# A change to a kernel

A Trainium2 kernel in raw Bass for eight cores. Each change is traced through the code before it is run; then its result is given, and at the end why.

## The inputs

From the reference program:

~~~python
D_MODEL = 1024
BATCH = 1
SEQ = 512
DEPTH = 1
CHUNK = 64
Q_BLOCK = 128
HEAD_DIM = 64
N_HEADS_FOX = D_MODEL // (2 * HEAD_DIM)
N_HEADS_DIFF = D_MODEL // (2 * HEAD_DIM)
FOX_WIDTH = N_HEADS_FOX * HEAD_DIM
DIFF_WIDTH = N_HEADS_DIFF * HEAD_DIM
MIX_WIDTH = FOX_WIDTH + DIFF_WIDTH
DIFF_HALF = HEAD_DIM // 2
IN_PROJ_WIDTH = 3 * FOX_WIDTH + N_HEADS_FOX + 3 * DIFF_WIDTH
REL_BUCKETS = 32
REL_MAX_DIST = 128
PLE_DIM = 256
PEER_HEADS = 8
PEER_N_KEYS = 128
PEER_N_EXPERTS = PEER_N_KEYS * PEER_N_KEYS
PEER_KEY_DIM = 256
PEER_TOPK = 16
PEER_TOKEN_BLOCK = 128
EPS = 1e-6
NEG_INF = -1e30
kernel_name = "fox_diffattn_peer_hybrid_layer"
_drawn_inputs = setup_inputs
def setup_inputs(seed: int = 0) -> dict:
    key = jax.random.key(seed)
    ks = jax.random.split(key, 32)
    nrm = lambda k, shape, scale: jax.random.normal(k, shape, jnp.float32) * scale
    gain = lambda k, shape: 1.0 + 0.1 * jax.random.normal(k, shape, jnp.float32)
    return {
        "x": nrm(ks[0], (BATCH, SEQ, D_MODEL), 1.0),
        "p": nrm(ks[1], (DEPTH, BATCH, SEQ, PLE_DIM), 1.0),
        "mix_norm": gain(ks[2], (DEPTH, D_MODEL)),
        "w_in": nrm(ks[3], (DEPTH, D_MODEL, IN_PROJ_WIDTH), D_MODEL ** -0.5),
        "b_f": 3.0 + 0.5 * jax.random.normal(ks[4], (DEPTH, N_HEADS_FOX), jnp.float32),
        "fox_q_gain": gain(ks[5], (DEPTH, HEAD_DIM)),
        "fox_k_gain": gain(ks[6], (DEPTH, HEAD_DIM)),
        "diff_q_gain": gain(ks[7], (DEPTH, DIFF_HALF)),
        "diff_k_gain": gain(ks[8], (DEPTH, DIFF_HALF)),
        "lambda_q1": nrm(ks[9], (DEPTH, DIFF_HALF), 0.1),
        "lambda_k1": nrm(ks[10], (DEPTH, DIFF_HALF), 0.1),
        "lambda_q2": nrm(ks[11], (DEPTH, DIFF_HALF), 0.1),
        "lambda_k2": nrm(ks[12], (DEPTH, DIFF_HALF), 0.1),
        "diff_sub_gain": gain(ks[13], (DEPTH, HEAD_DIM)),
        "rel_bias_table": nrm(ks[14], (REL_BUCKETS, N_HEADS_DIFF), 0.5),
        "w_out": nrm(ks[15], (DEPTH, MIX_WIDTH, D_MODEL), MIX_WIDTH ** -0.5),
        "peer_norm": gain(ks[16], (DEPTH, D_MODEL)),
        "peer_w_query": nrm(ks[17], (DEPTH, D_MODEL, PEER_HEADS * PEER_KEY_DIM), D_MODEL ** -0.5),
        "peer_sub_keys": nrm(ks[18], (DEPTH, PEER_HEADS, 2, PEER_N_KEYS, PEER_KEY_DIM // 2),
                             (PEER_KEY_DIM // 2) ** -0.5),
        "peer_expert_in": nrm(ks[19], (DEPTH, PEER_N_EXPERTS, D_MODEL), D_MODEL ** -0.5),
        "peer_expert_out": nrm(ks[20], (DEPTH, PEER_N_EXPERTS, D_MODEL), 0.5),
        "ple_norm": gain(ks[21], (DEPTH, D_MODEL)),
        "ple_w_gate": nrm(ks[22], (DEPTH, D_MODEL, D_MODEL), D_MODEL ** -0.5),
        "ple_w_proj": nrm(ks[23], (DEPTH, PLE_DIM, D_MODEL), PLE_DIM ** -0.5),
    }
def setup_inputs(seed=0):
    import zlib
    import numpy as np
    out = dict(_drawn_inputs(seed))
    spreads = {}
    factors = {'lambda_q2': 3.573, 'ple_norm': 3.442}
    for name, (base, spread) in spreads.items():
        noise = np.random.default_rng([zlib.crc32(name.encode()), seed]).standard_normal(out[name].shape)
        drawn = base * np.exp(spread * noise) if base else spread * noise
        out[name] = __import__('jax').numpy.asarray(drawn.astype(out[name].dtype))
    for name, factor in factors.items():
        out[name] = (out[name] * factor).astype(out[name].dtype)
    return out
~~~

## The kernel

This version passes the check below. Parts that the changes do not touch are left out, as marked.

~~~python
from contextlib import ExitStack
import numpy as np
import concourse.bass as bass
from concourse import mybir
ALU = mybir.AluOpType
ACT = mybir.ActivationFunctionType
AX_X = mybir.AxisListType.X
F32 = mybir.dt.float32
F32R = mybir.dt.float32r
U32 = mybir.dt.uint32
CORES = 8
P = 128
SEQ = 512
D = 1024
OWN = SEQ // CORES
# ... lines 16 to 21 left out
TILES = SEQ // P
CHUNKS = D // P
HEAD = 64
HALF = HEAD // 2
HEADS = 8
PAIRS = HEADS // 2
# ... lines 28 to 39 left out
STEPS = HEADS // 2
# ... lines 41 to 47 left out
EPS = 1e-6
# ... lines 49 to 52 left out
K_UNIT = TILES
VD_UNIT = TILES + 2 * PAIRS
# ... lines 55 to 59 left out
LOW_AT = 32
# ... lines 61 to 64 left out
def layer(nc, x_t, x, x_own_t, x_own, consts, own_masks, rows8, cols, peer_rows, lambdas, b_f, bucket_hot, rel_table,
          w_blocks, w_forget, w_q, w_out, w_query, sub_keys, experts, w_gate, w_proj, p_t, out,
          rel_flat):
    with ExitStack() as whole:
        def sem(name):
            return whole.enter_context(nc.semaphore(name))
        at = [(nc.sbuf_base + 31) // 32 * 32]
        def sb(name, shape, dtype=F32):
            size = int(np.prod(shape[1:])) * 4
            t = nc.alloc_sbuf_tensor_at(name, shape, dtype, offset=at[0])
            at[0] += (size + 31) // 32 * 32
            assert at[0] <= nc.sbuf_usable_end, (name, at[0] - nc.sbuf_usable_end)
            return t
        def sb_at(name, shape, offset, end, dtype=F32):
            size = int(np.prod(shape[1:])) * 4
            assert offset + size <= end, (name, offset + size - end)
            return nc.alloc_sbuf_tensor_at(name, shape, dtype, offset=offset)
        banks = whole.enter_context(nc.psum_tensor("banks", [P, 8, 512], F32))
# ... lines 83 to 101 left out
        early_at = at[0]
        w_query0 = sb("w_query0", [P, CHUNKS, 2, 2 * KEY_DIM])
        early_end = at[0]
        fz = sb_at("fz", [HEADS, 6, SEQ], early_at, early_end)
        k_parts = sb_at("k_parts", [P, 2, SEQ], early_at, early_end, F32R)
        q_high = sb_at("q_high", [P, 2, PAIRS, P], early_at + 2 * SEQ * 4, early_end, F32R)
        q_low = sb_at("q_low", [P, PAIRS, P], early_at + 4 * SEQ * 4, early_end, F32R)
        d_mask = sb_at("d_mask", [P, SEQ], early_at + 6 * SEQ * 4, early_end)
        sk_at = at[0]
        sk = sb("sk", [P, ROUNDS, QUARTERS, 2, KEYS])
# ... lines 112 to 117 stand in the diff
        own_forward = sb_at("own_forward", [P, HEADS], sk_at + 2 * SEQ * 4 + P * 8, at[0])
        late_at = at[0]
        nT_hi = sb("nT_hi", [P, CHUNKS, SEQ], F32R)
        nT_lo = sb("nT_lo", [P, CHUNKS, SEQ], F32R)
# ... lines 122 to 125 left out
        near_bias = sb("near_bias", [P, NEAR, HEADS])
# ... lines 127 to 129 left out
        w_f_parts = sb_at("w_f_parts", [P, CHUNKS, P], w_p_at, at[0], F32R)
        gate_at = at[0]
        f_mask = sb("f_mask", [P, SEQ])
        q_hot = sb("q_hot", [P, 2 * PAIRS, P])
        kT = sb("kT", [P, 2, SEQ])
        k_sq_at = at[0]
        k_sq = sb("k_sq", [P, SEQ])
        k_lo = sb_at("k_lo", [P, SEQ], k_sq_at, at[0], F32R)
        k_hi = sb("k_hi", [P, SEQ], F32R)
# ... lines 139 to 144 stand in the diff
        p_sb = sb("p_sb", [P, P_RING, SEQ])
        lam_tmp = sb_at("lam_tmp", [P, 64], p_at, at[0])
        lam_row = sb_at("lam_row", [P, 4 * HALF], p_at + 256, at[0])
        w_f = sb_at("w_f", [P, CHUNKS, HEADS], p_at + 1024, at[0])
        bf = sb_at("bf", [HEADS, 1], p_at + 2048, at[0])
        hot = sb_at("hot", [BUCKETS, REL_COLS], p_at + 2080, at[0])
        table = sb_at("table", [BUCKETS, HEADS], p_at + 2080 + REL_COLS * 4, at[0])
        mean_diag = sb_at("mean_diag", [P, TILES, P], p_at + 3 * SEQ * 4, at[0])
        pT_at = at[0]
        pT = sb("pT", [P, PAIRS, TILES, P])
        q_sq = sb_at("q_sq", [P, 512], pT_at + 2048, at[0])
        q_tok = sb_at("q_tok", [P, 512], pT_at + 4096, at[0])
        n_own = sb_at("n_own", [P, CHUNKS, OWN], pT_at + 6144, at[0])
        q_ms = sb_at("q_ms", [P, 4, 16], pT_at, at[0])
        diag = sb("diag", [P, 2, OWN])
        oT = sb("oT", [P, 2 * PAIRS, OWN])
        o_sq = sb_at("o_sq", [P, PAIRS, OWN], pT_at, at[0])
        wide_at = at[0]
        x_raw = sb("x_raw", [P, CHUNKS, X_AT + SEQ])
        x_sb = sb("x_sb", [P, TILES, D])
        wq_sb = sb_at("wq_sb", [P, CHUNKS, D], wide_at, at[0])
        w_o = sb_at("w_o", [P, CHUNKS, D], wide_at, at[0])
        end = at[0]
        at[0] = late_at
        w_query_late = sb("w_query_late", [P, STEPS - 2, CHUNKS, 2, 2 * KEY_DIM])
        turned_ring = sb_at("turned_ring", [P, 2 * (STEPS - 2), 2 * D], late_at, at[0])
        w_g_late = sb("w_g_late", [P, CHUNKS - EARLY_GATES, D])
# ... lines 172 to 179 left out
        w_query1 = sb("w_query1", [P, CHUNKS, 2, 2 * KEY_DIM])
        query_ring = sb_at("query_ring", [P, 2, 2 * D], at[0] - QUERY_BYTES, at[0])
        w_query_of = [w_query0, w_query1] + [w_query_late[:, k] for k in range(STEPS - 2)]
        w_g_first = sb_at("w_g_first", [P, D], bias_at, w_p_at)
# ... lines 184 to 219 left out
        small_in, x_in = sem("small_in"), [sem(f"x_in{i}") for i in range(TILES)]
# ... lines 221 to 223 left out
        wquery_in = [sem(f"wquery_in{k}") for k in range(STEPS)]
# ... lines 225 to 227 left out
        filled, eps_ready = sem("filled"), sem("eps_ready")
        ones_ready = sem("ones_ready")
        x_sq, x_mean, x_ln, x_ri, own_ri = sem("x_sq"), sem("x_mean"), sem("x_ln"), sem("x_ri"), sem("own_ri")
# ... lines 231 to 237 stand in the diff
        f_done, f_step, c_ready, c_moved = sem("f_done"), sem("f_step"), sem("c_ready"), sem("c_moved")
        f_low = sem("f_low")
# ... lines 240 to 244 left out
        k_squared, k_mean, k_ln, k_inv, k_ready = (sem("k_squared"), sem("k_mean"), sem("k_ln"), sem("k_inv"),
                                                   sem("k_ready"))
        q_parts, k_high_rows, k_low_rows = sem("q_parts"), sem("k_high_rows"), sem("k_low_rows")
        k_low, hot_ready = sem("k_low"), sem("hot_ready")
        s_done, s_far, s_max, s_neg, s_shift = sem("s_done"), sem("s_far"), sem("s_max"), sem("s_neg"), sem("s_shift")
        p_ready, t_inv, diag_ready = sem("p_ready"), sem("t_inv"), sem("diag_ready")
        pT_done, pT_ready, o_done, o_out = sem("pT_done"), sem("pT_ready"), sem("o_done"), sem("o_out")
# ... lines 252 to 268 left out
        QYT_BANK, Y_BANKS, GATE_BANKS, PLE_BANK = 6, (7, 4), (0, 1), 6
        S_BANKS, PT_BANK, PROJ_BANK, MEAN_BANK, O_BANK = (0, 1), 2, 4, 6, 7
# ... lines 271 to 278 stand in the diff
        TURNED_ORDER = (0, 2, 4, 6, 1, 3, 5, 7)
        PICKS_FROM = (0, 1, 8) + tuple(range(TOPK, PICKS, TOPK))
# ... lines 281 to 285 left out
        def tiles_of(n):
            return 1 if n < PAIRS else 2
# ... lines 288 to 292 left out
        def slot_free(engine, b):
            if b < K_BLOCK - 1:
                engine.wait_ge(vf_part, b + 1)
            else:
                engine.wait_ge(proj_done, TILES if b < K_BLOCK else K_UNIT + b - K_BLOCK + 1)
# ... lines 298 to 309 left out
        with nc.Block("layer") as block:
            @block.sync
            def _(sp):
# ... lines 313 to 322 left out
                first_chunks = CHUNKS - RAW_RING * D // (4 * KEY_DIM)
                def load_first_query(first, last):
                    sp.dma_start(w_query0[:, first:last].rearrange("p c s n -> p (c s n)"),
                                 w_query[0][:, first * 4 * KEY_DIM:last * 4 * KEY_DIM]).then_inc(wquery_in[0], 16)
                def load_keys(rnd):
                    half = ROUNDS * QUARTERS * KEYS
                    sp.dma_start(sk[:, rnd].rearrange("p s c n -> p (s c n)"),
                                 sub_keys[:, rnd * half:(rnd + 1) * half]).then_inc(sk_in, 16)
# ... lines 331 to 347 left out
                sp.dma_start(fz[:, 5, :], rows8[:, 0:SEQ]).then_inc(small_in, 16)
                sp.dma_start(bf[:], b_f).then_inc(small_in, 16)
                for i in range(TILES):
                    sp.dma_start(x_sb[:, i, :], x[i * P:(i + 1) * P, :]).then_inc(x_in[i], 16)
                sp.dma_start(n_own[:].rearrange("p c t -> p (c t)"), x_own_t).then_inc(own_in, 16)
                sp.wait_ge(filled, 5)
                for at_row in (0, LOW_AT):
                    sp.dma_start(hot_raw[at_row:at_row + HEADS, :], rows8[:, SEQ:]).then_inc(small_in, 16)
# ... lines 356 to 360 left out
                sp.wait_ge(n_lo, CHUNKS)
# ... lines 362 to 365 left out
                sp.wait_ge(x_sq, TILES)
# ... lines 367 to 372 left out
                for half in range(2):
                    windows = bass.AP(rel_flat.tensor, 0, [[HEADS, OWN], [1, NEAR * HEADS]])
# ... lines 375 to 382 left out
                for b in range(K_BLOCK + 5, BLOCKS):
                    load_block(b)
                    if b < K_BLOCK + 9:
                        load_out_weights(b - K_BLOCK - 5)
                    if b == K_BLOCK + 8:
# ... lines 388 to 408 stand in the diff
                sp.wait_ge(proj_done, UNITS)
                for k in range(2, STEPS):
                    sp.dma_start(w_query_late[:, k - 2].rearrange("p c s n -> p (c s n)"),
                                 w_query[k]).then_inc(wquery_in[k], 16)
# ... lines 413 to 418 left out
            def _(pool):
                nc.gpsimd.memset(w_f_parts[:].bitcast(F32), 0.0).then_inc(filled, 1)
                nc.gpsimd.memset(eps[:], EPS).then_inc(eps_ready, 1)
                nc.gpsimd.memset(ones[:], 1.0).then_inc(ones_ready, 1)
                nc.gpsimd.memset(q_hot[:], 0.0).then_inc(filled, 1)
# ... lines 424 to 431 stand in the diff
                    if b >= SPLIT_RING:
# ... lines 433 to 439 stand in the diff
                                      con[:, MEAN64:MEAN32 + P]).then_inc(hot_ready, 1)
# ... lines 441 to 446 stand in the diff
                    nc.gpsimd.tensor_tensor(k_lo[:], k_sq[:], k_hi[:].bitcast(F32), ALU.subtract).then_inc(k_low, 1)
                    if 1 <= n <= PAIRS:
# ... lines 449 to 457 left out
                for j in range(PICKS):
# ... lines 459 to 462 left out
                    elif j >= FIRST_RING:
# ... lines 464 to 469 left out
                for part, done in enumerate((gathered[(PICKS - 1) % RING], last_out)):
                    nc.gpsimd.indirect_dma_start(out=gathered_rows(PICKS - 1, part * D, (part + 1) * D),
                                                 out_offset=None, in_=experts.rearrange("e (a d) -> (e a) d", a=2),
                                                 in_offset=bass.IndirectOffsetOnAxis(ap=idx_parts[:, part:part + 1],
# ... lines 474 to 479 stand in the diff
                    def product(i, tokens, weight, first, last):
                        return nc.tensor.matmul(banks[:, VF_BANKS[i], :], tokens[:, c, i * P:(i + 1) * P], weight,
# ... lines 482 to 484 left out
                    if c < CHUNKS - 1:
                        for i in range(TILES):
                            product(i, nT_hi, hi, c == 0, False)
                        pe.wait_ge(n_lo, c + 1)
                        for i in range(TILES):
                            product(i, nT_lo, hi, False, False)
                        pe.wait_ge(dve_lo_made, c + 1 if c < 2 else b + 2)
                        for i in range(TILES):
                            t = product(i, nT_hi, lo, False, False)
                        if c % 2:
                            t.then_inc(vf_part, 1)
# ... lines 496 to 498 left out
                    for i in range(TILES):
# ... lines 500 to 502 left out
                def forget_chunk(c):
                    if c == 0:
                        pe.wait_ge(wf_lo, 1)
                    for n in (nT_hi, nT_lo):
                        t = nc.tensor.matmul(banks[:, F_BANK, :], w_f_parts[:, c, :], n[:, c, :],
                                             start=(c == 0 and n is nT_hi), stop=(c == CHUNKS - 1 and n is nT_lo))
                    if c == CHUNKS - 1:
                        t.then_inc(f_done, 1)
                def turn_means():
                    pe.wait_ge(ones_ready, 1)
                    pe.wait_ge(mean_turn, TILES)
                    for i in range(TILES):
                        t = nc.tensor.matmul(banks[:, ROW_BANK, i * P:(i + 1) * P], ones[:], mean_diag[:, i, :],
                                             start=True, stop=True)
                    t.then_inc(mean_rows, 1)
                def wide_chunk(u, c):
                    own = banks[:, PROJ_BANK + u % 2, :]
                    if u < VD_UNIT:
# ... lines 521 to 523 left out
                    if c == 0:
                        if u < K_UNIT + 2:
                            pe.wait_ge(v_out, u - K_UNIT + 1)
                        elif u - 2 < VD_UNIT:
                            pe.wait_ge(k_ready, u - 2 - K_UNIT + 1)
# ... lines 529 to 532 left out
                    first, last = c == 0, c == CHUNKS - 1
                    if u < VD_UNIT:
# ... lines 535 to 537 left out
                    else:
                        i = u % TILES
# ... lines 540 to 545 left out
                def narrow(bank, width, chunks, weight, stationary, n_chunks=CHUNKS, first=0):
                    for c in chunks:
                        for half in range(2):
                            t = nc.tensor.matmul(banks[half * OWN:(half + 1) * OWN, bank, 0:width], stationary(c),
                                                 weight(c, half), start=(c == first), stop=(c == n_chunks - 1))
                    return t
# ... lines 552 to 563 stand in the diff
                    nc.tensor.matmul(banks[:, MEAN_BANK, :], mean, k_lo[:], start=False, stop=True).then_inc(k_mean, 1)
                def pair_scores(n):
                    if n < PAIRS:
# ... lines 567 to 569 left out
                            pe.wait_ge(s_max, n - 1)
                        if n == 0:
                            pe.wait_ge(hot_ready, 2)
# ... lines 573 to 580 stand in the diff
                    m = n - PAIRS
                    for g in range(2):
                        s = slice(g * HEAD, (g + 1) * HEAD)
                        pe.wait_ge(k_low_rows, 2 * m + g + 1)
                        nc.tensor.matmul(banks[:, S_BANKS[g], :], q_high[:, g, m, :], k_parts[:, g, :], start=True,
                                         stop=False)
                        nc.tensor.matmul(banks[:, S_BANKS[g], :], q_low[s, m, :], k_parts[s, g, :], start=False,
                                         stop=True).then_inc(s_done, 1)
                def turn_weights(n):
                    if n >= 2:
                        pe.wait_ge(pT_ready, n - 1)
                    else:
                        pe.wait_ge(v_out, TILES)
                    for g in range(tiles_of(n)):
                        s = score_of(n, g)
                        pe.wait_ge(diag_ready, s + 1)
                        for i in range(TILES):
# ... lines 598 to 605 left out
                def times_values(n, tiles, first, last):
                    m = n % PAIRS
                    at_col = n * OWN
                    for i in tiles:
                        for g in range(2):
                            s = slice(g * OWN, (g + 1) * OWN)
                            t = nc.tensor.matmul(banks[s, O_BANK, at_col:at_col + OWN],
                                                 v_sb[:, i, m * P + g * HEAD:m * P + (g + 1) * HEAD], pT[:, m, i, s],
                                                 start=(first and i == 0), stop=(i == TILES - 1), skip_group_check=True)
                    if last:
                        t.then_inc(o_done, 1)
                def fox_values(n):
                    pe.wait_ge(pT_ready, n + 1)
                    pe.wait_ge(v_out, TILES)
                    if n == 0:
                        pe.wait_ge(q_ready, 6)
                    times_values(n, range(TILES), True, True)
                def diff_values(i):
# ... lines 624 to 630 stand in the diff
                    pe.wait_ge(n_own_ready, 1)
                    pe.wait_ge(own_ri, 1)
# ... lines 633 to 637 left out
                def turn_queries():
# ... lines 639 to 644 left out
                def distances():
                    pe.wait_ge(rel_in, 32)
                    for part in range(REL_COLS // P):
                        t = nc.tensor.matmul(banks[:, REL_BANK, part * HEADS:(part + 1) * HEADS],
                                             hot[:, part * P:(part + 1) * P], table[:], start=True, stop=True)
                    t.then_inc(rel_ps, 1)
                def own_forget():
                    pe.wait_ge(c_ready, 4)
                    nc.tensor.matmul(banks[:, C_BANK, 0:HEADS], own_c[:].rearrange("g a t -> g (a t)"),
                                     con[0:HEADS, IDENT:IDENT + HEADS], start=True, stop=True).then_inc(c_moved, 1)
                    pe.wait_ge(c_moved, 2)
                    nc.tensor.matmul(banks[:, C_BANK, 0:HEADS], con[OWN:P, TURN:TURN + P], own_forward[OWN:P, :],
                                     start=True, stop=True).then_inc(c_moved, 1)
                def own_inverse_rms():
                    pe.wait_ge(con_in, 16)
                    pe.wait_ge(x_ri, 1)
                    nc.tensor.matmul(banks[:, REL_BANK, 0:1], con[OWN:P, TURN:TURN + P], rstd[OWN:P, TILES - 1:TILES],
                                     start=True, stop=True).then_inc(own_ps, 1)
                between = {}
                def after(u, c, step, *args):
                    between.setdefault((u, c), []).append((step, args))
                after(K_UNIT, 1, turn_means)
# ... lines 667 to 684 stand in the diff
                    forget_chunk(c)
                    if c == 1:
                        distances()
                for u in range(K_UNIT, UNITS):
                    for c in range(CHUNKS):
# ... lines 690 to 698 left out
                def project_out(g, chunks):
                    return by_quarters(OUT_BANKS[g], chunks, lambda c, r: w_o[:, c, columns(r)],
                                       lambda c: oT[:, c, g * GROUP:(g + 1) * GROUP], 0, CHUNKS - 1)
# ... lines 702 to 704 left out
                diff_values(TILES - 1)
# ... lines 706 to 730 left out
                                            ident).then_inc(own_turned, 1)
                def own_chunk(g, c):
# ... lines 733 to 739 stand in the diff
                    for j in range(2):
                        pe.wait_ge(own_T, 2 * g + j + 1)
                        t = by_quarters(QY_BANKS[k % 2], range(j, CHUNKS, 2),
                                        lambda c, r: w_query_of[2 * rnd + r // 2][:, c, r % 2, :],
                                        lambda c: own_chunk(g, c), 0, CHUNKS - 1)
# ... lines 745 to 753 left out
                def query_scores(k):
# ... lines 755 to 758 left out
                    elif k == 1:
                        pe.wait_ge(h_ready, 4)
                    for c in range(2):
                        for r in range(QUARTERS):
                            t = nc.tensor.matmul(banks[quarter(r), S_BANKS[k % 2], c * KEYS:(c + 1) * KEYS],
# ... lines 764 to 810 left out
                def gates(g, chunks):
                    pe.wait_ge(wg_in, 48)
                    for c in chunks:
                        pe.wait_ge(own_T, 2 * (GROUPS + g) + c % 2 + 1)
                        t = by_quarters(GATE_BANKS[g], [c], lambda c, r: gate_weights(c)[:, columns(r)],
                                        lambda c: own_chunk(g, c), 0, CHUNKS - 1)
# ... lines 817 to 846 left out
            def _(act):
# ... lines 848 to 861 left out
                for k in range(2):
                    token_high(k)
# ... lines 864 to 870 stand in the diff
                token_high(4)
                high_part(2)
# ... lines 873 to 876 left out
                for i in range(TILES):
# ... lines 878 to 886 left out
                nc.scalar.activation(fz[:, 1, :], banks[0:HEADS, ROW_BANK, :], ACT.Ln).then_inc(row_ri, 1)
# ... lines 888 to 891 left out
                nc.scalar.activation(fz[:, 1, :], fz[:, 0, :], ACT.Abs, bias=bf[:]).then_inc(f_abs, 1)
                act.wait_ge(f_abs, 1)
                nc.scalar.activation(fz[:, 2, :], fz[:, 1, :], ACT.Exp, scale=-1.0).then_inc(f_abs, 1)
                act.wait_ge(f_abs, 2)
                nc.scalar.activation(fz[:, 1, :], fz[:, 2, :], ACT.Ln, bias=1.0).then_inc(f_abs, 1)
# ... lines 897 to 904 left out
                def key_squares(n):
                    act.wait_ge(proj_done, K_UNIT + n + 1)
                    if n:
                        act.wait_ge(k_mean, n)
                    for squares in (k_sq, k_hi):
                        nc.scalar.activation(squares[:], banks[:, PROJ_BANK + n % 2, :], ACT.Square).then_inc(k_squared, 1)
                def key_inverse(n):
                    act.wait_ge(k_mean, n + 1)
                    if n:
                        act.wait_ge(k_ready, n)
                    nc.scalar.activation(k_ri[:], banks[:, MEAN_BANK, :], ACT.Ln).then_inc(k_ln, 1)
                    act.wait_ge(k_ln, n + 1)
                    nc.scalar.activation(k_ri[:], k_ri[:], ACT.Exp, scale=-0.5).then_inc(k_inv, 1)
                def key_high_rows(n):
                    act.wait_ge(k_ready, n + 1)
                    if n > PAIRS:
                        act.wait_ge(s_done, score_of(n))
# ... lines 922 to 924 left out
                def weights(n):
                    for g in range(tiles_of(n)):
                        s = score_of(n, g)
                        act.wait_ge(s_shift, s + 1)
                        nc.scalar.activation(p_sb[:, s % P_RING, :], p_sb[:, s % P_RING, :], ACT.Exp,
                                             bias=shift[:, s:s + 1], accum_out=total[:, s:s + 1]).then_inc(p_ready, 1)
# ... lines 931 to 937 stand in the diff
                    if n < 2 * PAIRS:
# ... lines 939 to 944 stand in the diff
                o_flat = o_sq[:].rearrange("p n t -> p (n t)")
                nc.scalar.activation(o_flat, banks[:, O_BANK, PAIRS * OWN:], ACT.Square).then_inc(sub_sq, 1)
# ... lines 947 to 960 left out
                def query_out(k):
# ... lines 962 to 975 left out
                    nc.scalar.copy(scores[:, k].rearrange("p c n -> p (c n)"),
                                   banks[:, S_BANKS[k % 2], 0:2 * KEYS]).then_inc(sc_out, 1)
# ... lines 978 to 1027 left out
            def _(dve):
# ... lines 1029 to 1033 left out
                def value_out(t, u):
                    dve.wait_ge(proj_done, u + 1)
                    if t == 0:
                        dve.wait_ge(x_ri, 1)
                    if t >= TILES:
                        dve.wait_ge(o_done, PAIRS)
                    bank = PROJ_BANK + u % 2 if t >= TILES else VF_BANKS[t]
                    nc.vector.tensor_scalar(v_sb[:, t % TILES, :], banks[:, bank, :], rstd[:, t % TILES:t % TILES + 1],
                                            None, ALU.mult).then_inc(v_out, 1)
# ... lines 1043 to 1056 left out
                nc.vector.tensor_tensor(w_f_parts[:, :, LOW_AT:LOW_AT + HEADS], w_f[:],
                                        w_f_parts[:, :, 0:HEADS].bitcast(F32), ALU.subtract).then_inc(wf_lo, 1)
# ... lines 1059 to 1062 left out
                nc.vector.tensor_copy(rel_sb[:].rearrange("p c g -> p (c g)"),
                                      banks[:, REL_BANK, 0:REL_COLS // P * HEADS]).then_inc(rel_out, 1)
# ... lines 1065 to 1070 left out
                nc.vector.tensor_tensor(n_own[:], n_own[:], x_raw[:, :, 0:1].to_broadcast([P, CHUNKS, OWN]),
                                        ALU.mult).then_inc(n_own_ready, 1)
                dve.wait_ge(x_sq, TILES)
                nc.vector.tensor_scalar(mean_eps, ssq, 1.0 / D, EPS, ALU.mult, ALU.add).then_inc(x_mean, 1)
                dve.wait_ge(x_mean, 1)
                dve.wait_ge(con_in, 16)
                for i in range(TILES):
                    nc.vector.tensor_scalar(mean_diag[:, i, :], ident, mean_eps[:, i:i + 1], None,
                                            ALU.mult).then_inc(mean_turn, 1)
                for t in range(TILES):
                    value_out(t, t)
# ... lines 1082 to 1093 stand in the diff
                dve.wait_ge(f_low, 1)
                nc.vector.tensor_tensor(fz[:, 0, :], banks[0:HEADS, F_BANK, :], fz[:, 3, :], ALU.add).then_inc(f_step, 1)
# ... lines 1096 to 1114 left out
                dve.wait_ge(f_abs, 3)
# ... lines 1116 to 1124 left out
                dve.wait_ge(filled, 5)
                nc.vector.tensor_scalar(c_rows[0:HEADS], fz[:, 2, :], -1.0, None, ALU.mult).then_inc(c_ready, 1)
                dve.wait_ge(c_ready, 1)
                nc.vector.scalar_tensor_tensor(out=c_rows[LOW_AT:LOW_AT + HEADS], in0=fz[:, 2, :], scalar=-1.0,
                                               in1=c_rows[0:HEADS].bitcast(F32), op0=ALU.mult,
                                               op1=ALU.subtract).then_inc(c_ready, 1)
                for half in range(2):
                    nc.vector.tensor_copy(own_c[:, half, :], fz[:, 2, OWN_AT:SEQ]).then_inc(c_ready, 1)
                dve.wait_ge(c_moved, 1)
                nc.vector.tensor_copy(own_forward[:], banks[:, C_BANK, 0:HEADS]).then_inc(c_moved, 1)
                dve.wait_ge(c_moved, 3)
                for half in range(2):
                    s = slice(half * OWN, (half + 1) * OWN)
                    nc.vector.tensor_copy(c_col[s, :], banks[s, C_BANK, half:HEADS:2]).then_inc(c_moved, 1)
# ... lines 1139 to 1165 left out
                def spread_queries():
                    dve.wait_ge(q_turned, 1)
                    dve.wait_ge(filled, 3)
# ... lines 1169 to 1178 left out
                def key_norm(n):
                    dve.wait_ge(k_inv, n + 1)
                    if 2 <= n < PAIRS + 2:
                        dve.wait_ge(s_done, n - 1)
                    nc.vector.tensor_tensor(kT[:, n % 2, :], banks[:, PROJ_BANK + n % 2, :], k_ri[:],
                                            ALU.mult).then_inc(k_ready, 1)
                def split_queries(part):
                    dve.wait_ge(q_ready, 6)
                    for g in range(2) if part == 0 else ():
                        s = slice(g * HEAD, (g + 1) * HEAD)
                        nc.vector.tensor_copy(q_high[s, g], q_hot[s, PAIRS:, :]).then_inc(q_parts, 1)
                    if part:
                        g = part - 1
                        s, other = slice(g * HEAD, (g + 1) * HEAD), slice((1 - g) * HEAD, (2 - g) * HEAD)
                        dve.wait_ge(q_parts, 2)
                        nc.vector.tensor_tensor(q_low[s], q_hot[s, PAIRS:, :], q_high[s, g].bitcast(F32),
                                                ALU.subtract).then_inc(q_parts, 1)
                        nc.vector.tensor_copy(q_high[other, g], q_high[s, g].bitcast(F32)).then_inc(q_parts, 1)
                def key_low_rows(n):
                    for g in range(2):
                        s, other = slice(g * HEAD, (g + 1) * HEAD), slice((1 - g) * HEAD, (2 - g) * HEAD)
                        dve.wait_ge(k_high_rows, 2 * (n - PAIRS) + g + 1)
                        nc.vector.tensor_tensor(k_parts[other, g, :], kT[s, n % 2, :], k_parts[s, g, :].bitcast(F32),
                                                ALU.subtract).then_inc(k_low_rows, 1)
                def score_max(n, g):
                    s = score_of(n, g)
                    fox_pair = n < PAIRS
                    dve.wait_ge(s_done, s + 1)
                    if s == 0:
                        dve.wait_ge(mask_in, 32)
                    if s >= P_RING:
                        dve.wait_ge(pT_done, s - P_RING + 1)
                    if not fox_pair and g == 0:
                        dve.wait_ge(bias_ready, n - PAIRS + 1)
                    if not fox_pair:
                        near = near_bias[:, :, 2 * (n - PAIRS) + g]
                        farthest = far_top[:, s % P_RING:s % P_RING + 1]
                        nc.vector.tensor_tensor_reduce(out=p_sb[:, s % P_RING, 0:FAR], in0=banks[:, S_BANKS[g], 0:FAR],
                                                       in1=d_mask[:, 0:FAR], scale=1.0, scalar=LOWEST, op0=ALU.add,
                                                       op1=ALU.max, accum_out=farthest).then_inc(s_far, 1)
                        nc.vector.tensor_tensor_reduce(out=p_sb[:, s % P_RING, FAR:], in0=banks[:, S_BANKS[g], FAR:],
                                                       in1=near, scale=1.0, scalar=LOWEST, op0=ALU.add,
                                                       op1=ALU.max, accum_out=top[:, s:s + 1]).then_inc(s_max, 1)
                        dve.wait_ge(s_far, s - PAIRS + 1)
                        dve.wait_ge(s_max, s + 1)
                        nc.vector.tensor_scalar(shift[:, s:s + 1], top[:, s:s + 1], farthest, -1.0, ALU.max,
                                                ALU.mult).then_inc(s_shift, 1)
                        return
                    nc.vector.tensor_tensor_reduce(out=p_sb[:, s % P_RING, :], in0=banks[:, S_BANKS[n % 2], :],
                                                   in1=f_mask[:], scale=1.0, scalar=LOWEST, op0=ALU.add, op1=ALU.max,
                                                   accum_out=top[:, s:s + 1]).then_inc(s_max, 1)
                    dve.wait_ge(s_max, s + 1)
                    nc.vector.tensor_scalar(shift0[:, n:n + 1], top[:, s:s + 1], c_col[:, n:n + 1], -1.0, ALU.add,
                                            ALU.mult).then_inc(s_neg, 1)
                    dve.wait_ge(s_neg, n + 1)
                    nc.vector.tensor_tensor(shift[:, s:s + 1], shift0[:, n:n + 1], c_col[:, n:n + 1],
                                            ALU.add).then_inc(s_shift, 1)
                def weight_diag(n, g):
                    s = score_of(n, g)
                    if s == PAIRS:
                        dve.wait_ge(lam_step, 6)
                    dve.wait_ge(p_ready, s + 1)
                    nc.vector.reciprocal(inv[:, s:s + 1], total[:, s:s + 1]).then_inc(t_inv, 1)
                    dve.wait_ge(t_inv, s + 1)
                    if n < PAIRS:
                        nc.vector.tensor_scalar(p_sb[:, s % P_RING, :], p_sb[:, s % P_RING, :], inv[:, s:s + 1], None,
                                                ALU.mult).then_inc(diag_ready, 1)
                        return
                    if s >= PAIRS + 2:
                        dve.wait_ge(pT_done, s - 1)
                    nc.vector.tensor_scalar(diag[:, s % 2, :], ident2, inv[:, s:s + 1], sign[:], ALU.mult,
                                            ALU.mult).then_inc(diag_ready, 1)
                def weights_out(n):
                    dve.wait_ge(pT_done, score_of(n, tiles_of(n) - 1) + 1)
                    if n >= PAIRS:
# ... lines 1254 to 1285 stand in the diff
                nc.vector.scalar_tensor_tensor(out=oT[:, PAIRS:, :].rearrange("p n t -> p (n t)"),
                                               in0=banks[:, O_BANK, PAIRS * OWN:], scalar=col[:, SUB_G:SUB_G + 1],
# ... lines 1288 to 1315 left out
                def choose(k):
# ... lines 1317 to 1321 left out
                    def each(op, after=(0, 0)):
                        done = []
                        for c in range(2):
                            if after[c]:
                                dve.wait_ge(top_step, after[c])
# ... lines 1327 to 1488 left out
def kernel(x, p, mix_norm, w_in, b_f, fox_q_gain, fox_k_gain, diff_q_gain, diff_k_gain, lambda_q1,
# ... lines 1490 to 1546 left out
    args = [nc.dram_tensor(f"in_{name}", in_maps[0][f"in_{name}"].shape, F32, kind="ExternalInput").ap()
            for name in _PARTS]
    args.append(nc.dram_tensor("out", (P, HALF_D), F32, kind="ExternalOutput").ap())
    args.append(nc.dram_tensor("rel_flat", (REL_COLS, HEADS), F32).ap())
# ... lines 1551 to 1555 left out
~~~

## The check

Each version is built for the chip and then run in the instruction-level simulator with its race detector on. The run must end, and the outputs must be finite and agree with the reference within bounds. A version can fail by a data race, a semaphore race, a deadlock, NaN or inf, wrong values, a read of memory that it has not written, or a refusal by the build. The simulator fills memory that was never written with NaN and refuses most reads of bytes that still belong to an earlier tile.

## Change 1, to the kernel above

~~~diff
--- before.py
+++ after.py
@@ -112,6 +112,7 @@
         x_dup1 = sb_at("x_dup1", [P, D], sk_at, at[0])
         c_rows = sb_at("c_rows", [P, SEQ], sk_at, at[0], F32R)
         hot_raw = sb_at("hot_raw", [LOW_AT + HEADS, PAIRS * P], early_at + 7 * SEQ * 4, early_end)
+        e_rows = sb_at("e_rows", [P, SEQ], early_at + 7 * SEQ * 4, early_end, F32R)
         head_hot = sb_at("head_hot", [P, PAIRS, P], sk_at + SEQ * 4, at[0], F32R)
         own_c = sb_at("own_c", [HEADS, 2, OWN], sk_at + 2 * SEQ * 4, at[0])
         rel_sb = sb_at("rel_sb", [P, REL_COLS // P, HEADS], sk_at + 2 * SEQ * 4 + P * 4, at[0])
@@ -139,6 +140,7 @@
         mean_hi = sb("mean_hi", [P, 2, P], F32R)
         k_ri = sb("k_ri", [P, SEQ])
         ones = sb("ones", [P, P])
+        e_ones = sb("e_ones", [P, P], F32R)
         v_at = at[0]
         v_sb = sb("v_sb", [P, TILES, FOX_WIDTH])
         p_at = at[0]
@@ -231,7 +233,8 @@
         own_ps = sem("own_ps")
         mean_turn, mean_rows, row_ri, eps_rows = sem("mean_turn"), sem("mean_rows"), sem("row_ri"), sem("eps_rows")
         n_hi, n_lo, n_own_ready = sem("n_hi"), sem("n_lo"), sem("n_own_ready")
-        vf_part, f_abs = sem("vf_part"), sem("f_abs")
+        vf_part, f_abs, warmed = sem("vf_part"), sem("f_abs"), sem("warmed")
+        e_zero = sem("e_zero")
         wf_hi, wf_lo = sem("wf_hi"), sem("wf_lo")
         hi_made, lo_made = sem("hi_made"), sem("lo_made")
         dve_lo_made = sem("dve_lo_made")
@@ -271,8 +274,9 @@
         F_BANK, Q_BANK, C_BANK, QT_BANK = 0, 1, 0, 7
         VF_BANKS, ROW_BANK, REL_BANK = (4, 5, 2, 3), 7, 1
         BLOCKS_BESIDE = {0: (6, 7), 1: (8,), 2: (9,), 3: (10,), 4: (11,), 5: (12, 13), 6: (14, 15)}
-        EARLY_CHUNKS = (5, 7)
-        SCORE_AT, TURN_AT = 2, 7
+        EARLY_CHUNK = 5
+        WARM_UP = 12
+        SCORE_AT, TURN_AT = 4, 1
         LIFT_GROUP, TURN_GROUP, MEAN_GROUP = 2, 3, 4
         EMBED_BEFORE = (PICKS - 7, PICKS - 6)
         GATES_BEFORE = range(PICKS - 5, PICKS - 1)
@@ -388,21 +392,19 @@
                         sp.dma_start(w_p[:], w_proj.rearrange("(c p) n -> p c n", p=P)).then_inc(ple_in, 16)
                         sp.dma_start(p_sbT[:], p_t.rearrange("(c p) n -> p c n", p=P)).then_inc(ple_in, 16)
                         sp.wait_ge(c_moved, 5)
-                        sp.wait_ge(hot_ready, 2)
                         load_keys(1)
-                        for c in EARLY_CHUNKS:
-                            load_first_query(c, c + 1)
+                        load_first_query(EARLY_CHUNK, EARLY_CHUNK + 1)
+                sp.wait_ge(s_done, PAIRS)
+                load_keys(0)
                 low_made(sp, BLOCKS - 1)
                 sp.dma_start(w_query1[:, first_chunks:].rearrange("p c s n -> p (c s n)"),
                              w_query[1][:, first_chunks * 4 * KEY_DIM:]).then_inc(wquery_in[1], 16)
-                sp.wait_ge(k_mean, 2 * PAIRS)
-                load_keys(0)
                 sp.wait_ge(proj_done, VD_UNIT)
                 sp.dma_start(w_query1[:, 0:first_chunks].rearrange("p c s n -> p (c s n)"),
                              w_query[1][:, 0:first_chunks * 4 * KEY_DIM]).then_inc(wquery_in[1], 16)
                 sp.wait_ge(s_max, 3 * PAIRS)
-                load_first_query(0, EARLY_CHUNKS[0])
-                load_first_query(EARLY_CHUNKS[0] + 1, EARLY_CHUNKS[1])
+                load_first_query(0, EARLY_CHUNK)
+                load_first_query(EARLY_CHUNK + 1, CHUNKS)
                 gates = w_gate.rearrange("(c p) n -> p c n", p=P)
                 sp.dma_start(w_g_first[:], gates[:, 0, :]).then_inc(wg_in, 16)
                 sp.dma_start(w_g_early[:], gates[:, 1:EARLY_GATES, :]).then_inc(wg_in, 16)
@@ -424,8 +426,11 @@
                 nc.gpsimd.memset(sign[0:OWN], 1.0).then_inc(filled, 1)
                 nc.gpsimd.memset(hot_raw[:], 0.0).then_inc(filled, 1)
                 nc.gpsimd.memset(c_rows[:].bitcast(F32), 0.0).then_inc(filled, 1)
-                pool.wait_ge(filled, 5)
-                nc.gpsimd.memset(head_hot[OWN:P, 0, :].bitcast(F32), 1.0).then_inc(ones_ready, 1)
+                nc.gpsimd.memset(head_hot[:].bitcast(F32), 0.0).then_inc(filled, 1)
+                nc.gpsimd.memset(e_ones[:].bitcast(F32), 0.0).then_inc(filled, 1)
+                pool.wait_ge(filled, 7)
+                for row in (OWN, OWN + LOW_AT):
+                    nc.gpsimd.memset(e_ones[row:row + 1].bitcast(F32), 1.0).then_inc(ones_ready, 1)
                 def low_part(b):
                     pool.wait_ge(hi_made, b + 2)
                     s = slot(b)
@@ -433,7 +438,7 @@
                         slot_free(pool, b - SPLIT_RING)
                     nc.gpsimd.tensor_tensor(w_lo[:, s, :], w_raw[:, b % RAW_RING, :], w_hi[:, s, :].bitcast(F32),
                                             ALU.subtract).then_inc(lo_made, 1)
-                pool.wait_ge(ones_ready, 2)
+                pool.wait_ge(ones_ready, 3)
                 low_part(K_BLOCK)
                 pool.wait_ge(con_in, 16)
                 nc.gpsimd.tensor_copy(mean_hi[:].rearrange("p m q -> p (m q)"),
@@ -441,6 +446,8 @@
                 pool.wait_ge(small_in, 16 * SMALL_LOADS)
                 nc.gpsimd.tensor_copy(head_hot[0:LOW_AT + HEADS].rearrange("g n p -> g (n p)"),
                                       hot_raw[:]).then_inc(hot_ready, 1)
+                pool.wait_ge(hot_ready, 2)
+                nc.gpsimd.memset(e_rows[:].bitcast(F32), 0.0).then_inc(e_zero, 1)
                 low_part(K_BLOCK + 1)
                 for n in range(2 * PAIRS):
                     pool.wait_ge(k_squared, 2 * n + 2)
@@ -474,6 +481,11 @@
                                                                                      axis=0)).then_inc(done, 16)
             @block.tensor
             def _(pe):
+                pe.wait_ge(filled, 1)
+                for k in range(WARM_UP):
+                    t = nc.tensor.matmul(banks[:, ROW_BANK, :], w_f_parts[:, 0, :],
+                                         w_f_parts[:, 0:4, :].rearrange("p c n -> p (c n)"), start=True, stop=True)
+                t.then_inc(warmed, 1)
                 def value_chunk(c):
                     b, s = c // 2, slice(c % 2 * 512, (c % 2 + 1) * 512)
                     hi, lo = w_hi[:, slot(b), s], w_lo[:, slot(b), s]
@@ -552,12 +564,11 @@
                 def key_means(n):
                     if n == 0:
                         pe.wait_ge(eps_rows, 2)
-                        pe.wait_ge(ones_ready, 2)
+                        pe.wait_ge(ones_ready, 3)
                         pe.wait_ge(hot_ready, 1)
                     else:
                         pe.wait_ge(k_ln, n)
-                    nc.tensor.matmul(banks[:, MEAN_BANK, :], head_hot[OWN:P, 0, :], c_rows[OWN:P, :], start=True,
-                                     stop=False)
+                    nc.tensor.matmul(banks[:, MEAN_BANK, :], e_ones[:], e_rows[:], start=True, stop=False)
                     pe.wait_ge(k_low, n + 1)
                     mean = mean_hi[:, n // PAIRS, :]
                     nc.tensor.matmul(banks[:, MEAN_BANK, :], mean, k_hi[:], start=False, stop=False)
@@ -573,8 +584,7 @@
                             pe.wait_ge(c_moved, 5)
                             pe.wait_ge(q_ready, 6)
                         nc.tensor.matmul(banks[:, S_BANKS[n % 2], :], q_hot[:, n, :], keys, start=True, stop=False)
-                        nc.tensor.matmul(banks[:, S_BANKS[n % 2], :], head_hot[0:LOW_AT + HEADS, n, :],
-                                         c_rows[0:LOW_AT + HEADS, :], start=False, stop=True).then_inc(s_done, 1)
+                        nc.tensor.matmul(banks[:, S_BANKS[n % 2], :], head_hot[:, n, :], c_rows[:], start=False, stop=True).then_inc(s_done, 1)
                         return
                     pe.wait_ge(s_max, score_of(n))
                     pe.wait_ge(q_parts, 6)
@@ -624,7 +634,7 @@
                     pe.wait_ge(pT_ready, 2 * PAIRS)
                     pe.wait_ge(v_out, TILES + i + 1)
                     if i == 0:
-                        pe.wait_ge(o_out, PAIRS)
+                        pe.wait_ge(o_out, 1)
                     for n in range(PAIRS, 2 * PAIRS):
                         times_values(n, [i], n == PAIRS, i == TILES - 1 and n == 2 * PAIRS - 1)
                 def queries():
@@ -667,18 +677,25 @@
                 after(K_UNIT, 3, own_inverse_rms)
                 after(K_UNIT, 7, queries)
                 after(K_UNIT, 7, key_means, 0)
-                after(K_UNIT + 1, 2, own_forget)
-                after(K_UNIT + 1, 7, turn_queries)
+                after(K_UNIT + 1, 5, own_forget)
+                after(K_UNIT + 2, 1, turn_queries)
                 for n in range(2 * PAIRS):
                     u = K_UNIT + n
                     if n:
                         after(u + 1, 3, key_means, n)
-                    after(u + 2, (0 if n else 2) if n < PAIRS else SCORE_AT, pair_scores, n)
-                    after(u + 2, (6 if n else 7) if n < PAIRS else TURN_AT, turn_weights, n)
-                    if n < PAIRS:
+                    if n == 0:
+                        after(u + 2, 5, pair_scores, n)
+                        after(u + 3, 1, turn_weights, n)
+                        after(u + 3, 6, fox_values, n)
+                    elif n < PAIRS:
+                        after(u + 2, 0, pair_scores, n)
+                        after(u + 2, 6, turn_weights, n)
                         after(u + 3, 0, fox_values, n)
-                after(VD_UNIT + 2, 0, diff_values, 0)
-                after(VD_UNIT + 2, 6, diff_values, 1)
+                    else:
+                        after(u + 2, SCORE_AT, pair_scores, n)
+                        after(u + 3, TURN_AT, turn_weights, n)
+                after(VD_UNIT + 2, 5, diff_values, 0)
+                after(VD_UNIT + 3, 0, diff_values, 1)
                 after(VD_UNIT + 3, 5, diff_values, 2)
                 for c in range(CHUNKS):
                     value_chunk(c)
@@ -733,7 +750,7 @@
                     return n2T[:, g, c % 2, quarter(c // 2)]
                 def query_step(k):
                     g, rnd = k // ROUNDS, k % ROUNDS
-                    pe.wait_ge(wquery_in[2 * rnd], 16 if rnd else 64)
+                    pe.wait_ge(wquery_in[2 * rnd], 16 if rnd else 48)
                     pe.wait_ge(wquery_in[2 * rnd + 1], 16 if rnd else 32)
                     if k >= 2:
                         pe.wait_ge(qy_out, k - 1)
@@ -864,7 +881,7 @@
                     first_high(k)
                 token_high(2)
                 act.wait_ge(wf_in, 16)
-                act.wait_ge(filled, 1)
+                act.wait_ge(warmed, 1)
                 nc.scalar.copy(w_f_parts[:, :, 0:HEADS], w_f[:]).then_inc(wf_hi, 1)
                 high_part(1)
                 token_high(3)
@@ -931,7 +948,7 @@
                 for n in range(2 * PAIRS + 1):
                     if n < 2 * PAIRS:
                         key_squares(n)
-                    if n:
+                    if n > 1:
                         weights(n - 1)
                     for b in BLOCKS_BESIDE.get(n, ()):
                         high_part(b)
@@ -939,6 +956,8 @@
                         key_inverse(n)
                     if n == 0:
                         query_inverse()
+                    if n == 1:
+                        weights(0)
                     if PAIRS <= n < 2 * PAIRS:
                         key_high_rows(n)
                 act.wait_ge(o_done, PAIRS + 1)
@@ -1082,12 +1101,12 @@
                 dve.wait_ge(own_ps, 1)
                 nc.vector.tensor_copy(own_r, banks[:, REL_BANK, 0:1]).then_inc(own_ri, 1)
                 dve.wait_ge(mean_rows, 1)
-                dve.wait_ge(filled, 5)
-                nc.vector.tensor_scalar(c_rows[OWN:OWN + 1], banks[OWN:OWN + 1, ROW_BANK, :], EPS, None,
+                dve.wait_ge(e_zero, 1)
+                nc.vector.tensor_scalar(e_rows[OWN:OWN + 1], banks[OWN:OWN + 1, ROW_BANK, :], EPS, None,
                                         ALU.mult).then_inc(eps_rows, 1)
                 dve.wait_ge(eps_rows, 1)
-                nc.vector.scalar_tensor_tensor(out=c_rows[OWN + LOW_AT:OWN + LOW_AT + 1], in0=banks[OWN:OWN + 1, ROW_BANK, :],
-                                               scalar=EPS, in1=c_rows[OWN:OWN + 1].bitcast(F32), op0=ALU.mult,
+                nc.vector.scalar_tensor_tensor(out=e_rows[OWN + LOW_AT:OWN + LOW_AT + 1], in0=banks[OWN:OWN + 1, ROW_BANK, :],
+                                               scalar=EPS, in1=e_rows[OWN:OWN + 1].bitcast(F32), op0=ALU.mult,
                                                op1=ALU.subtract).then_inc(eps_rows, 1)
                 dve.wait_ge(f_done, 1)
                 nc.vector.tensor_copy(fz[:, 3, :], banks[LOW_AT:LOW_AT + HEADS, F_BANK, :]).then_inc(f_low, 1)
@@ -1254,32 +1273,38 @@
                         dve.wait_ge(o_done, n - PAIRS + 1)
                     nc.vector.tensor_copy(pT[:, n % PAIRS].rearrange("p i t -> p (i t)"),
                                           banks[:, PT_BANK + n % 2, :]).then_inc(pT_ready, 1)
-                def fox_out(n):
-                    dve.wait_ge(o_done, n + 1)
-                    nc.vector.tensor_copy(oT[:, n, :], banks[:, O_BANK, n * OWN:(n + 1) * OWN]).then_inc(o_out, 1)
+                def fox_out():
+                    dve.wait_ge(o_done, PAIRS)
+                    nc.vector.tensor_copy(oT[:, 0:PAIRS, :].rearrange("p n t -> p (n t)"),
+                                          banks[:, O_BANK, 0:PAIRS * OWN]).then_inc(o_out, 1)
+                def pair_weights(n):
+                    for g in range(tiles_of(n)):
+                        score_max(n, g)
+                    for g in range(tiles_of(n)):
+                        weight_diag(n, g)
                 key_norm(0)
                 scale_queries()
                 sign_of_tiles()
                 spread_queries()
-                for n in range(1, 2 * PAIRS + 1):
-                    if 1 <= n <= 2 * PAIRS:
-                        for g in range(tiles_of(n - 1)):
-                            score_max(n - 1, g)
-                        for g in range(tiles_of(n - 1)):
-                            weight_diag(n - 1, g)
-                    if n < 2 * PAIRS:
-                        key_norm(n)
-                    if 1 <= n <= 2 * PAIRS:
-                        if n == 2 * PAIRS:
-                            value_out(TILES, VD_UNIT)
-                        weights_out(n - 1)
-                        if n <= PAIRS:
-                            fox_out(n - 1)
-                    if 1 <= n < PAIRS:
+                key_norm(1)
+                pair_weights(0)
+                weights_out(0)
+                split_queries(0)
+                for n in range(2, 2 * PAIRS):
+                    pair_weights(n - 1)
+                    key_norm(n)
+                    if n >= PAIRS:
+                        key_low_rows(n)
+                    weights_out(n - 1)
+                    if n < PAIRS:
                         split_queries(n - 1)
-                    if PAIRS <= n < 2 * PAIRS:
-                        key_low_rows(n)
-                for t in range(1, TILES):
+                    if n == PAIRS + 1:
+                        fox_out()
+                value_out(TILES, VD_UNIT)
+                pair_weights(2 * PAIRS - 1)
+                value_out(TILES + 1, VD_UNIT + 1)
+                weights_out(2 * PAIRS - 1)
+                for t in range(2, TILES):
                     value_out(TILES + t, VD_UNIT + t)
                 dve.wait_ge(sub_ri, 1)
                 dve.wait_ge(scaled, 3)
~~~

### Trace

1. The diff, hunk by hunk.
 - Adds `e_rows` [P,512] F32R at `early_at+7*SEQ*4` (over `hot_raw`) and `e_ones` [P,128] F32R (512 bytes). Adds semaphores `warmed` and `e_zero`.
 - Constants: one early query chunk (5), `WARM_UP`=12, `SCORE_AT`=4, `TURN_AT`=1.
 - SP: drops the `hot_ready` wait, gates `load_keys(0)` on `s_done`≥4, and loads query chunks 5, 0..4, 6..7.
 - Pool: zeroes all of `head_hot` and `e_ones`, sets two rows of `e_ones` to 1, and zeroes `e_rows` after the hot copy.
 - PE: warm-up matmuls into bank 7; key means from `e_ones`/`e_rows`; fox scores over 128 partitions; `o_out` wait of 1; a new step table; `wquery_in[0]` wait of 48.
 - ACT: waits `warmed`; `weights(0)` moves after `key_inverse(1)`.
 - DVE: eps rows go to `e_rows`; one `fox_out`; loop reordered.

2. Early region. A query chunk is 2*256*4 = 2048 bytes, and eight make 16384. `fz` covers 0..12288, `k_parts` 0..4096, `q_high` 4096..8192, `q_low` 8192..10240, `d_mask` 12288..14336, `e_rows` 14336..16384. Early chunk 5 is `fz` row 5, free as before. Chunk 7 is now `e_rows`. Could its load beat the last key mean? It follows `sp.wait_ge(s_max, 3 * PAIRS)`. The 12th maximum follows `s_done` 12, `k_low_rows` 8, `key_norm(7)`, `k_inv` 8 and `k_mean` 8. Closed. Increments on `wquery_in[0]` are 3*16 = 48, as waited.

3. Does the zeroing of `e_rows` destroy `hot_raw` before it is copied? Pool copies it with `.then_inc(hot_ready, 1)` (second increment), then runs `pool.wait_ge(hot_ready, 2)` before the memset. The wait also covers different Q7 cores, which the Trainium skill's GPSIMD page says program order does not. DVE writes row 64 only after `dve.wait_ge(e_zero, 1)` and row 96 after `eps_rows` 1. PE waits `eps_rows` 2. All bytes are written and ordered.

4. Does the new DVE wait on pool close a cycle? Pool reaches `e_zero` after `low_part(K_BLOCK)`, `con_in` and all small loads. DVE has already passed `mean_rows`, which comes from `turn_means` after chunk 1 of unit 4; that unit's weights include block 4. The `hot_raw` loads need `filled` 5. The small loads already gated pool's block 5. Some SP lines between are left out; no printed line makes small loads depend on DVE work after this point.

5. `filled`: w_f_parts 1, q_hot 2, sign 3, hot_raw 4, c_rows 5, head_hot 6, e_ones 7. The old waits at 1, 3 and 5 keep their meaning. Rows 64 and 96 of `e_ones` follow the wait at 7; `ones_ready` is then 1+2 = 3, matching both changed waits. Start partitions 64 and 96 are quadrant starts.

6. Key-mean values: e_ones is one only at rows 64 and 96, so the product is high plus low eps, as with the old block of ones times two nonzero rows. Fox scores now contract rows 40..127 too: `head_hot` is zero there, and `c_rows` is zero there since the eps rows moved out. Its memset reaches PE through DVE's `filled` 5, `c_ready` and `c_moved` 5; `head_hot` reaches PE through `hot_ready` 2.

7. `load_keys(0)` covers bytes 0..4096 of `sk`: `c_rows` and `head_hot`. Their last readers are the four fox scores, which end at `s_done` 4. Key means no longer read them. Round 1 starts at 4096, with `own_c`, `rel_sb` and `own_forward`; `c_moved` 5 covers the forget buffers, and `hot_raw` is not there, so the dropped `hot_ready` wait protects nothing there.

8. Warm-up: PE reads zeroed `w_f_parts` (128 stationary columns, 4*128 = 512 moving) after `filled` 1, into bank 7, one full bank. Does ACT overwrite the operand? `act.wait_ge(warmed, 1)` closes it; the next bank 7 writes, in `turn_means`, are PE's own and start their groups.

9. First trips. K_UNIT=4. PE: own_forget (5,5), turn_queries (6,1), key_means(1) (6,3), scores(0) (6,5), scores(1) (7,0), turn(0) (7,1), key_means(2) (7,3), then fox_values(0) and turn(1) at (7,6) in that registration order. DVE's `key_norm(1)` before `pair_weights(0)` needs `k_inv` 2. ACT reaches `key_inverse(1)` before `weights(0)`, from `k_mean` 2 at (6,3). Unit 7 chunk 0 then gets `k_ready` 2. `weights(0)` needs scores(0), already issued. `key_squares(2)` follows it and feeds (7,3). No cycle.

10. Middle trip n=5. `pair_weights(4)` uses scores at (10,4). `key_norm(5)` needs key_means(5) at (10,3). `key_low_rows(5)` needs ACT's `key_high_rows(5)`, which waits `s_done` 6, also from (10,4). `weights_out(4)` needs turn(4) at (11,1), and unit 11 needs `k_ready` 6, given before that. For n=4, `key_low_rows(4)` now precedes `weights_out(3)` and needs only `k_ready` 5 from ACT's side. For n=6, `weight_diag(5)` needs `pT_done` 5 and 6, both from (11,1), and scores(5) follow at (11,4). Closed.

11. Last trips. scores(7) at (13,4) need `k_low_rows` 8, made before `weights_out(6)`. `value_out(4)` gives `v_out` 5 for unit 14. turn(7) is at (14,1); `value_out(5)` needs `proj_done` 14, reached. `weights_out(7)` gives `pT_ready` 8 for diff_values(0) at (14,5). Unit 15 and diff_values(1) need `v_out` 6, supplied before `weights_out(7)`. diff_values(2) needs `v_out` 7, from unit 14. All are met.

12. Bank 7: is the single `fox_out` read ever beside a PE write? It waits `o_done` 4, the last fox write; the next writer is diff_values(0), which waits `o_out` 1. Fox groups of different pairs do not interleave, and the diff sums still clear bits only at n=4, i=0. Whether a left-out line waits for a higher `o_out` cannot be read. The printed wait has the new count, and fox reads of `oT` on PE follow it.

13. `weights` count: 0 in trip 1, then 1..7 in trips 2..8, once each. Space grows by 512 bytes, but the total cannot be formed. The F32R memsets use the `bitcast(F32)` form and the matmul shapes fit one bank.

14. Forecast: no fault is met on the printed lines. The riskiest new access is the `e_rows` memset over `hot_raw`, closed by `pool.wait_ge(hot_ready, 2)`. Residual risk lies in left-out waits and the unformed space total.

Verdict before the run: it passes the check (chance of passing: 86 in 100).

### Result

The version passed the check. It also gave the right result on a Trainium2 chip.

## Why change 1 passed

A near version deadlocked:

~~~text
DeadlockException: Deadlock detected!
simulate(): machine quiescent with 17 timeline(s) still parked — deadlock:
  core 0 I-1504: parked on SemWait { wait: SyncWait { sync_type: semaphore, id: 126, ant_name: Some("wquery_in0"), wait_mode: sem_ge_imm, wait_value: Some(64), wait_reg: None }, receive_overhead_ns: 12 }
  core 0 I-2411: parked on SemWait { wait: SyncWait { sync_type: semaphore, id: 219, ant_name: Some("qy_ps"), wait_mode: sem_ge_imm, wait_value: Some(1), wait_reg: None }, receive_overhead_ns: 4 }
[cut]
~~~

From that version to this one:

~~~diff
--- before.py
+++ after.py
@@ -751,5 +751,5 @@
                 def query_step(k):
                     g, rnd = k // ROUNDS, k % ROUNDS
-                    pe.wait_ge(wquery_in[2 * rnd], 16 if rnd else 64)
+                    pe.wait_ge(wquery_in[2 * rnd], 16 if rnd else 48)
                     pe.wait_ge(wquery_in[2 * rnd + 1], 16 if rnd else 32)
                     if k >= 2:
~~~

One place where this change can break is the count on `wquery_in[0]`. Before the change, the first query weights came in four DMAs: chunks 5 and 7 early, then 0 to 4, then 6. At 16 each, that is 64.

The change makes them three: `load_first_query(EARLY_CHUNK, EARLY_CHUNK + 1)`, `load_first_query(0, EARLY_CHUNK)` and `load_first_query(EARLY_CHUNK + 1, CHUNKS)`. They still cover all eight chunks but add only 48. The line `pe.wait_ge(wquery_in[2 * rnd], 16 if rnd else 48)` asks for exactly that.

The near version differs only in keeping 64. Its message shows I-1504 parked on `wquery_in0` with `wait_value: Some(64)`, a value never reached. I-2411, parked on `qy_ps` at 1, is likely a consumer of the query product that the stuck PE never issued. The rule comes from the code and the message: a wait above the sum of all increments never ends.

Chunk 7 has to move late because its bytes, 14336 to 16384 of the early region, now hold `e_rows`, which every key mean reads. `sp.wait_ge(s_max, 3 * PAIRS)` stands before its load, and by then the eighth key mean is done. The earlier tenant, `hot_raw`, is safe because `pool.wait_ge(hot_ready, 2)` stands before the zeroing.

The trace in hindsight. Step 2 decided it: it placed chunk 7 on `e_rows`, followed `s_max` 12 back to `k_mean` 8, and counted 3*16 = 48, the very count whose absence hung the near version. The last step named the `e_rows` memset as riskiest; the near run bears on the query count instead, and a version without the `hot_ready` wait was not run.

Step 4 leaned on left-out load lines. Step 11 leaned on left-out waits for what units 14 and 15 need of `v_out`. Step 12 left open another `o_out` wait, and step 13 left the space total unformed. The build and the completed simulator run settle the space doubt and show no hang from those lines; the chip run separately gave the right result.

To carry over. When a change merges or splits DMAs that increment one semaphore, recount 16 per `dma_start` against every wait on it; and when a chunk's bytes gain a new tenant, check that its load comes after the tenant's last read.
